# A change to a kernel

A Trainium2 kernel in Tile. Each change is traced through the code before it is run; then its result is given, and at the end why.

## The inputs

From the reference program:

~~~python
D_MODEL = 2048
BATCH = 1
SEQ = 256
DEPTH = 1
N_MEM = 256
HG_HEADS = 16
HG_KDIM = 128
HG_VDIM = 128
D_HG = HG_HEADS * HG_KDIM
D_HG_V = HG_HEADS * HG_VDIM
M2_HEADS = 32
M2_HEADDIM = 64
D_M2 = M2_HEADS * M2_HEADDIM
M2_GROUPS = 8
M2_DSTATE = 128
M2_CONV = 4
D_XBC = D_M2 + 2 * M2_GROUPS * M2_DSTATE
CHUNK = 64
XA_HEADS = 4
XA_HEADDIM = D_MODEL // XA_HEADS
D_FF = 5632
FFN_CONV = 3
NORM_EPS = 1e-6
M2_NORM_EPS = 1e-5
LB_FLOOR = 1e-30
IN_SPLITS = (D_HG, D_HG, D_HG_V, D_HG_V, D_M2, D_XBC, M2_HEADS, D_MODEL, D_MODEL)
N_IN = D_HG + D_HG + D_HG_V + D_HG_V + D_M2 + D_XBC + M2_HEADS + D_MODEL + D_MODEL
kernel_name = "hybrid_hgrn2_mamba2_gated_xattn_convglu"
_drawn_inputs = setup_inputs
def setup_inputs(seed: int = 0) -> dict:
    key = jax.random.key(seed)
    ks = jax.random.split(key, 32)
    L = DEPTH
    f32 = jnp.float32
    def nrm(k, shape, scale):
        return jax.random.normal(k, shape, f32) * scale
    dt0 = jnp.exp(jax.random.uniform(ks[8], (L, M2_HEADS), f32) * (math.log(0.1) - math.log(0.001))
                  + math.log(0.001))
    return {
        "x": nrm(ks[0], (BATCH, SEQ, D_MODEL), 1.0),
        "mem": nrm(ks[1], (BATCH, N_MEM, D_MODEL), 1.0),
        "mix_norm_g": 1.0 + nrm(ks[2], (L, D_MODEL), 0.02),
        "w_in": nrm(ks[3], (L, D_MODEL, N_IN), D_MODEL ** -0.5),
        "hg_lb_logits": 1.0 + nrm(ks[4], (L, D_HG), 0.3),
        "hg_norm_g": 1.0 + nrm(ks[5], (L, D_HG_V), 0.02),
        "m2_conv_w": nrm(ks[6], (L, M2_CONV, D_XBC), M2_CONV ** -0.5),
        "m2_conv_b": nrm(ks[7], (L, D_XBC), 0.02),
        "m2_dt_bias": dt0 + jnp.log(-jnp.expm1(-dt0)),
        "m2_A_log": jnp.log(jax.random.uniform(ks[9], (L, M2_HEADS), f32, 1.0, 16.0)),
        "m2_D": 1.0 + nrm(ks[10], (L, M2_HEADS), 0.1),
        "m2_norm_g": 1.0 + nrm(ks[11], (L, D_M2), 0.02),
        "w_branch_hg": nrm(ks[12], (L, D_HG_V, D_MODEL), D_HG_V ** -0.5),
        "w_branch_m2": nrm(ks[13], (L, D_M2, D_MODEL), D_M2 ** -0.5),
        "w_out": nrm(ks[14], (L, D_MODEL, D_MODEL), D_MODEL ** -0.5),
        "mem_norm_g": 1.0 + nrm(ks[15], (D_MODEL,), 0.02),
        "xa_norm_g": 1.0 + nrm(ks[16], (L, D_MODEL), 0.02),
        "xa_wq": nrm(ks[17], (L, D_MODEL, D_MODEL), D_MODEL ** -0.5),
        "xa_wkv": nrm(ks[18], (L, D_MODEL, 2 * D_MODEL), D_MODEL ** -0.5),
        "xa_wo": nrm(ks[19], (L, D_MODEL, D_MODEL), D_MODEL ** -0.5),
        "ffn_norm_g": 1.0 + nrm(ks[20], (L, D_MODEL), 0.02),
        "ffn_w_up": nrm(ks[21], (L, D_MODEL, 2 * D_FF), D_MODEL ** -0.5),
        "ffn_conv_w": nrm(ks[22], (L, FFN_CONV, D_FF), FFN_CONV ** -0.5),
        "ffn_conv_b": nrm(ks[23], (L, D_FF), 0.02),
        "ffn_w_down": nrm(ks[24], (L, D_FF, D_MODEL), D_FF ** -0.5),
        "final_norm_g": 1.0 + nrm(ks[25], (D_MODEL,), 0.02),
    }
def setup_inputs(seed=0):
    import zlib
    import numpy as np
    out = dict(_drawn_inputs(seed))
    spreads = {}
    factors = {'hg_norm_g': 5.746,
     'm2_conv_b': 4.096,
     'm2_norm_g': 6.069,
     'mem_norm_g': 8.0,
     'xa_norm_g': 8.0,
     'ffn_norm_g': 4.325,
     'ffn_conv_b': 6.233,
     'final_norm_g': 2.725}
    for name, (base, spread) in spreads.items():
        noise = np.random.default_rng([zlib.crc32(name.encode()), seed]).standard_normal(out[name].shape)
        drawn = base * np.exp(spread * noise) if base else spread * noise
        out[name] = __import__('jax').numpy.asarray(drawn.astype(out[name].dtype))
    for name, factor in factors.items():
        out[name] = (out[name] * factor).astype(out[name].dtype)
    return out
~~~

## The kernel

This version passes the check below. Parts that the changes do not touch are left out, as marked.

~~~python
from contextlib import ExitStack
import numpy as np
import concourse.bass as bass
import concourse.tile as tile
from concourse import mybir
from concourse._compat import with_exitstack
F32 = mybir.dt.float32
F32R = mybir.dt.float32r
I32 = mybir.dt.int32
U8 = mybir.dt.uint8
AF = mybir.ActivationFunctionType
ALU = mybir.AluOpType
# ... lines 13 to 15 left out
P = 128
T = 256
D = 2048
KD = D // P
FF = 5632
KF = FF // P
FP = 4
FPK = KF // FP
HEADS = 16
GROUPS = 8
EPS = 1e-6
M2_EPS = 1e-5
LN2 = 0.6931471805599453
LEVELS = (1, 2, 4, 8, 16, 32, 64)
PCOLS = {}
_off = 0
for _n, _w in (("mem_g", KD), ("mix_g", KD), ("xa_g", KD), ("ffn_g", KD), ("fin_g", KD),
               ("hg_g", KD), ("m2_g", KD), ("lb", KD), ("m2_cw", 128), ("m2_cb", 32),
               ("m2_d", KD), ("f_cw", KF * 3), ("f_cb", KF), ("dtb", 1), ("alog", 1)):
    PCOLS[_n] = (_off, _w)
    _off += _w
NPAR = _off
SMALL = 5
B = 32
NS = 6
MASKW = SMALL * B
CONSTW = P + T + P + B
@with_exitstack
def hybrid_trunk(ctx, tc, xT, memT, par, cst, msk, w_k0, w_ka, w_va, w_hg, w_hv, w_ghg, w_bhg, w_dt,
                 w_m2, w_gm2, w_bm2, w_out, w_q, w_o, w_up, w_dn, outT):
    nc = tc.nc
    V, S, G, PE = nc.vector, nc.scalar, nc.gpsimd, nc.tensor
    cp = ctx.enter_context(tc.tile_pool(name="cp", bufs=1))
    dp = ctx.enter_context(tc.tile_pool(name="dp", bufs=1, space=DRAM))
    big = ctx.enter_context(tc.tile_pool(name="big", bufs=1))
    wp = ctx.enter_context(tc.tile_pool(name="wp", bufs=3))
# ... lines 52 to 57 stand in the diff
            order += [w_hv[h // 4, i] for i in range(4)]
        order += [w_hg[h, i] for i in range(3)]
    order += [w_dt[0]] + [w_m2[0, i] for i in range(6)]
    for n in range(KD):
        order += [w_ghg[n], w_bhg[n]]
    for g in range(1, GROUPS):
        order += [w_m2[g, i] for i in range(6)]
    NF = 3
    order += [w_gm2[n] for n in range(NF)]
    for n in range(KD):
        if n + NF < KD:
            order.append(w_gm2[n + NF])
        order.append(w_bm2[n])
    order += [w_out[n] for n in range(KD)]
# ... lines 72 to 74 left out
    order += [w_up[c, i] for c in range(KF) for i in range(2)]
    order += [w_dn[n, i] for n in range(KD) for i in range(FP)]
    AHEAD = 2
    WB = 5
    ready = []
    state = {"issued": 0, "used": 0}
    def halves(w, c, d):
        raw, cols, parts = w
        half = (cols // 256) * 128
        a, b = (0, half) if c < half else (half, cols)
        if c == a:
            hi = wp.tile([P, 1024], F32R, name="hi", bufs=WB)
            lo = wp.tile([P, 1024], F32R, name="lo", bufs=WB)
            parts.append((a, b, hi, lo))
        _, _, hi, lo = parts[-1]
        S.copy(out=hi[:, c - a:d - a], in_=raw[:, c:d])
        V.tensor_tensor(out=lo[:, c - a:d - a], in0=raw[:, c:d],
                        in1=hi[:, c - a:d - a].bitcast(F32), op=ALU.subtract)
    def fetch(pool=wp, name="raw", bufs=3):
        src = order[state["issued"]]
        state["issued"] += 1
        w = (pool.tile([P, 2048], F32, name=name, bufs=bufs), src.shape[1], [])
        return src, w
    def issue():
        src, w = fetch()
        cols = w[1]
        nc.sync.dma_start(out=w[0][:, 0:cols], in_=src)
        half = (cols // 256) * 128
        halves(w, 0, half)
        halves(w, half, cols)
        ready.append(w[2])
    background = []
    def step():
        for gen in list(background):
            if next(gen, False) is False:
                background.remove(gen)
# ... lines 111 to 116 stand in the diff
    def weights():
        step()
        prefetch(1 + AHEAD)
        state["used"] += 1
        return viewer(ready.pop(0))
    def viewer(parts):
        def view(j, width):
            for a, b, hi, lo in parts:
                if a <= j * width < b:
# ... lines 126 to 150 stand in the diff
        for i in range(4):
            w = weights()
            for j in range(4):
                k = 4 * i + j
                wh, wl = w(j, 512)
# ... lines 156 to 164 stand in the diff
        S.copy(out=tmp, in_=ps[:, T:2 * T])
        V.tensor_tensor(out=out, in0=ps[:, 0:T], in1=tmp, op=ALU.add)
    def join_add(pool, ps, res, out):
        tmp = pool.tile([P, T], F32, name="jt", bufs=2)
        V.tensor_tensor(out=out, in0=ps[:, 0:T], in1=res, op=ALU.add)
        S.copy(out=tmp, in_=ps[:, T:2 * T])
        V.tensor_tensor(out=out, in0=out, in1=tmp, op=ALU.add)
    def split_scaled(dst, src, g):
        S.activation(out=dst[:, 0:T], in_=src, func=AF.Copy, scale=g)
        V.scalar_tensor_tensor(out=dst[:, T:2 * T], in0=src, scalar=g, in1=dst[:, 0:T].bitcast(F32),
                               op0=ALU.mult, op1=ALU.subtract)
    def split(dst, src):
        S.copy(out=dst[:, 0:T], in_=src)
        V.tensor_tensor(out=dst[:, T:2 * T], in0=src, in1=dst[:, 0:T].bitcast(F32), op=ALU.subtract)
    def rsqrt(out, ps, scale, eps_t):
        S.activation(out=out, in_=ps, func=AF.Ln, bias=eps_t, scale=scale)
        S.activation(out=out, in_=out, func=AF.Exp, scale=-0.5)
    def sumsq(pool, acc, src, first):
        if first:
            S.activation(out=acc, in_=src, func=AF.Square)
        else:
            sq = pool.tile([P, T], F32, name="sq", bufs=2)
            S.activation(out=sq, in_=src, func=AF.Square)
# ... lines 188 to 199 stand in the diff
    s2 = big.tile([P, KD, 512], F32R, name="s2")
    par_t = cp.tile([P, NPAR], F32, name="par_t")
    cst_t = cp.tile([P, CONSTW], F32, name="cst_t")
    msk_t = cp.tile([P, MASKW], U8, name="msk_t")
    ones = cp.tile([P, P], F32, name="ones")
    eps_t = cp.tile([P, 1], F32, name="eps_t")
    eps2_t = cp.tile([P, 1], F32, name="eps2_t")
    G.memset(ones, 1.0)
    G.memset(eps_t, EPS)
    G.memset(eps2_t, M2_EPS)
    def pc(name, i=0, n=1):
        o, _ = PCOLS[name]
        return par_t[:, o + i:o + i + n]
    eye = cst_t[:, 0:P]
    smask = cst_t[:, P:P + T]
    tri = cst_t[:, P + T:P + T + P]
    eyeb = cst_t[:, P + T + P:CONSTW]
    kT_d = dp.tile([P, KD, T], F32, name="kT_d")
    h2_d = dp.tile([P, KD, T], F32, name="h2_d")
    cum_d = dp.tile([32, T], F32, name="cum_d")
    r_mc = cp.tile([P, 2], F32, name="r_mc")
    with tc.tile_pool(name="st", bufs=1) as st:
        mraw = st.tile([P, KD, T], F32, name="mraw")
        xraw = big.tile([P, KD, T], F32, name="h")
        mski = st.tile([P, MASKW], I32, name="mski")
        macc = st.tile([P, T], F32, name="macc")
        xacc = st.tile([P, T], F32, name="xacc")
        r_mb = st.tile([P, T], F32, name="r_mb")
        r_xb = st.tile([P, T], F32, name="r_xb")
        nc.scalar.dma_start(out=par_t[:, 0:8 * KD], in_=par[:, 0:8 * KD])
# ... lines 230 to 236 stand in the diff
        def first_block(k, raw):
            split_scaled(s1[:, k, :], mraw[:, k, :], pc("mem_g", k))
            hi = wp.tile([P, 1024], F32R, name="hi", bufs=WB)
            lo = wp.tile([P, 1024], F32R, name="lo", bufs=WB)
            for c, d in ((0, W // 2), (W // 2, W)) if k < 2 else ((0, W),):
                S.copy(out=hi[:, c:d], in_=raw[:, c:d])
                V.tensor_tensor(out=lo[:, c:d], in0=raw[:, c:d], in1=hi[:, c:d].bitcast(F32),
# ... lines 244 to 252 stand in the diff
            if kk == 0:
                for k in range(2):
                    nc.sync.dma_start(out=mraw[:, k, :], in_=memT[:, k, :])
                    nc.sync.dma_start(out=raw[:, k * W:(k + 1) * W],
                                      in_=w_k0[kk, :, k * W:(k + 1) * W])
            else:
                nc.sync.dma_start(out=mraw[:, 2 * kk:2 * kk + 2, :], in_=memT[:, 2 * kk:2 * kk + 2, :])
                nc.sync.dma_start(out=raw, in_=w_k0[kk])
            for i in range(2):
# ... lines 262 to 292 stand in the diff
                    split(s2[:, k, :], u)
            kt = st.tile([P, T], F32, name="kt", bufs=2)
            join(st, ps, kt)
            V.tensor_tensor(out=kt, in0=kt, in1=r_mb, op=ALU.mult)
            nc.sync.dma_start(out=kT_d[:, n, :], in_=kt)
        V.tensor_copy(out=msk_t, in_=mski)
        lb = st.tile([P, 4, KD], F32, name="lb")
        V.tensor_tensor(out=lb[:, 0], in0=pc("lb", 0, KD), in1=pc("lb", 0, KD), op=ALU.subtract)
        S.activation(out=lb[:, 0], in_=lb[:, 0], func=AF.Exp)
        V.reciprocal(out=lb[:, 1], in_=lb[:, 0])
        V.tensor_tensor(out=lb[:, 0], in0=lb[:, 0], in1=lb[:, 1], op=ALU.mult)
        V.tensor_tensor(out=lb[:, 1], in0=lb[:, 0], in1=lb[:, 0], op=ALU.subtract)
        qsc = cp.tile([P, KD], F32, name="qsc")
        V.tensor_scalar(out=qsc, in0=lb[:, 1], scalar1=-(P ** -0.5), scalar2=P ** -0.5,
                        op0=ALU.mult, op1=ALU.add)
        V.tensor_scalar(out=lb[:, 2], in0=lb[:, 1], scalar1=1e-30, scalar2=2.0 ** 60,
                        op0=ALU.max, op1=ALU.mult)
        S.activation(out=lb[:, 3], in_=lb[:, 2], func=AF.Ln)
        lnl = cp.tile([P, KD], F32, name="lnl")
        nlnl = cp.tile([P, KD], F32, name="nlnl")
        V.tensor_scalar(out=lnl, in0=lb[:, 3], scalar1=-60.0 * LN2, scalar2=None, op0=ALU.add)
        V.tensor_scalar(out=nlnl, in0=lnl, scalar1=-1.0, scalar2=None, op0=ALU.mult)
    pm = big.tile([P, KD, T], F32, name="h")
    mx = ctx.enter_context(ExitStack())
    mp = mx.enter_context(tc.tile_pool(name="mp", bufs=1))
# ... lines 318 to 320 left out
    ones_r = mp.tile([P, P], F32R, name="ones_r")
    V.tensor_copy(out=ones_r, in_=ones)
# ... lines 323 to 326 left out
        S.activation(out=w, in_=x, func=AF.Exp, scale=-1.0)
        S.activation(out=w, in_=w, func=AF.Ln, bias=1.0)
    def free(t, off, dims):
        return bass.AP(t.tensor, t.offset + off, [list(t.ap[0])] + [list(d) for d in dims])
    vtok = {}
    def hg_project(h):
        if h % 4 == 0:
            ps = project_tok(s2)
            v = mp.tile([P, 2, 512], F32, name="vc", bufs=2)
            for g in range(2):
                S.copy(out=v[:, g, :], in_=ps[g])
            vtok["v"] = v
        v = vtok["v"]
        kq = mp.tile([P, 2, T], F32, name="kq", bufs=2)
        zz = mp.tile([P, 2, T], F32, name="sz", bufs=2)
        ps = project(s2)
        tmp = mp.tile([P, T], F32, name="jt", bufs=2)
        S.activation(out=tmp, in_=ps[:, T:2 * T], func=AF.Copy, scale=qsc[:, h:h + 1])
        V.scalar_tensor_tensor(out=kq[:, 1, :], in0=ps[:, 0:T], scalar=qsc[:, h:h + 1], in1=tmp,
                               op0=ALU.mult, op1=ALU.add)
        ps = project(s2)
        join(mp, ps, zz[:, 0, :])
        ps = project(s2)
        join(mp, ps, zz[:, 1, :])
        return kq, zz, v
    def hg_scan(h, kq, zz, v):
        hv = (h % 4) * P
        w = mp.tile([P, 3, T], F32, name="w", bufs=1)
        S.activation(out=w[:, 0:2, :], in_=zz, func=AF.Abs)
        S.activation(out=w[:, 2, :], in_=zz[:, 0, :], func=AF.Abs, bias=nlnl[:, h:h + 1])
        softplus_neg_abs(w, w, absolute=True)
        lf = mp.tile([P, T], F32, name="lf", bufs=1)
        V.tensor_scalar(out=lf, in0=zz[:, 0, :], scalar1=lnl[:, h:h + 1], scalar2=0.0,
                        op0=ALU.max, op1=ALU.min)
        V.tensor_tensor(out=lf, in0=lf, in1=w[:, 0, :], op=ALU.subtract)
        V.tensor_tensor(out=lf, in0=lf, in1=w[:, 2, :], op=ALU.add)
        bb = mp.tile([P, 2, T], F32, name="bb", bufs=1)
        V.tensor_tensor_scan(out=bb[:, 1, :], data0=smask, data1=lf, initial=0.0,
                             op0=ALU.mult, op1=ALU.add)
        S.mul(out=bb[:, 0, :], in_=bb[:, 1, :], mul=-1.0)
        t = mp.tile([P, T], F32, name="t", bufs=1)
# ... lines 368 to 374 stand in the diff
        ql = mp.tile([P, T // B, B + B // 2], F32, name="ql", bufs=1)
        q1 = ql[:, :, B:B + B // 2]
        S.copy(out=ql[:, :, 0:B], in_=kq[:, 1, :].rearrange("p (b t) -> p b t", t=B))
        S.activation(out=q1, in_=free(lf, 1, [(B, T // B), (2, B // 2)]), func=AF.Exp)
        e = [mp.tile([P, 3, T], F32, name=f"e{j}", bufs=1) for j in range(2)]
        lev = {hw: e[i // 3][:, i % 3, :] for i, hw in enumerate(LEVELS[1:])}
        for j in range(2):
            for hw in LEVELS[1 + 3 * j:4 + 3 * j]:
                nb = T // (2 * hw)
                V.tensor_tensor(out=lev[hw].rearrange("p (n c i) -> p n c i", c=2, i=hw),
                                in0=free(bb, 0, [(2 * hw, nb), (T + hw, 2), (1, hw)]),
                                in1=free(bb, hw - 1, [(2 * hw, nb), (T, 2), (0, hw)]),
                                op=ALU.subtract)
            S.activation(out=e[j], in_=e[j], func=AF.Exp)
        ec = mp.tile([P, T], F32, name="ec", bufs=1)
        S.activation(out=ec[:, 0:P], in_=bb[:, 0, 0:P], func=AF.Exp, bias=bb[:, 1, P - 1:P])
        S.activation(out=ec[:, P:T], in_=bb[:, 1, P:T], func=AF.Exp)
        yield True
        V.tensor_tensor(out=q1, in0=q1, in1=free(kq, T + 1, [(B, T // B), (2, B // 2)]), op=ALU.mult)
        for hw in LEVELS[1:]:
            nb = T // (2 * hw)
            ev = lev[hw].rearrange("p (n c i) -> p n c i", c=2, i=hw)
            V.tensor_tensor(out=ev, in0=ev, in1=free(kq, 0, [(2 * hw, nb), (T + hw, 2), (1, hw)]),
# ... lines 398 to 418 stand in the diff
        V.copy_predicated(out=sm[:, :, 1:B:2], mask=free(msk_t, 1, [(0, 2), (2, B // 2)]),
                          data=l0[:, :, B:W1])
        for i in range(1, SMALL):
# ... lines 422 to 462 stand in the diff
        V.scalar_tensor_tensor(out=so, in0=so, scalar=pc("hg_g", h), in1=r,
                               op0=ALU.mult, op1=ALU.mult)
        split(yh[:, h, :], so)
    yh = big.tile([P, KD, 512], F32R, name="s1")
    for h in range(HEADS):
        background.append(hg_scan(h, *hg_project(h)))
    dt_tok = cp.tile([P, 2, 32], F32, name="dt_tok")
    cum_tok = cp.tile([P, 2, 32], F32, name="cum_tok")
    def m2_dt():
        ps = project(s2)
        raw = mp.tile([P, T], F32, name="t", bufs=1)
        join(mp, ps, raw)
        V.tensor_scalar(out=raw[0:32], in0=raw[0:32], scalar1=pc("dtb")[0:32], scalar2=None,
                        op0=ALU.add)
        w = mp.tile([P, T], F32, name="lf", bufs=1)
        softplus_neg_abs(raw[0:32], w[0:32])
        V.scalar_tensor_tensor(out=raw[0:32], in0=raw[0:32], scalar=0.0, in1=w[0:32],
                               op0=ALU.max, op1=ALU.add)
        an = mp.tile([P, 1], F32, name="sq", bufs=1)
        S.activation(out=an[0:32], in_=pc("alog")[0:32], func=AF.Exp)
        V.tensor_scalar(out=w[0:32], in0=raw[0:32], scalar1=an[0:32], scalar2=-1.0,
# ... lines 484 to 497 stand in the diff
    def m2_chunk(g, i):
        return 2 * g + i if i < 2 else (16 + g if i == 2 else 24 + g)
    def m2_project(g):
        sz = mp.tile([P, 6, T], F32, name="sz", bufs=2)
        cb = mp.tile([P, 4, T], F32, name="vc", bufs=2)
        nc.sync.dma_start(out=cb, in_=cum_d[4 * g:4 * g + 4, :].partition_broadcast(P))
        for i in range(4):
            c = m2_chunk(g, i)
            ps = project(s2)
            raw = mp.tile([P, T], F32, name="t", bufs=1)
            join(mp, ps, raw)
            o = sz[:, i, :]
            S.activation(out=o, in_=raw, func=AF.Identity, bias=pc("m2_cb", c),
                         scale=pc("m2_cw", 4 * c + 3))
            for s in range(1, 4):
                V.scalar_tensor_tensor(out=o[:, s:T], in0=raw[:, 0:T - s],
# ... lines 514 to 518 left out
        return sz, cb
    def m2_scan(g, sz, cb):
        S.activation(out=sz, in_=sz, func=AF.Silu)
        lm = [mp.tile([P, 2, 3 * P], F32, name=f"e{j}", bufs=1) for j in range(2)]
        for j in range(4):
            hd = 4 * g + j
            l = lm[j // 2][:, j % 2, :]
            S.activation(out=l[:, 0:T], in_=cb[:, j, :], func=AF.Relu, scale=-1.0,
                         bias=cum_tok[:, 0, hd:hd + 1])
            S.activation(out=l[:, T:3 * P], in_=cb[:, j, P:T], func=AF.Relu, scale=-1.0,
                         bias=cum_tok[:, 1, hd:hd + 1])
        for j in range(2):
            S.activation(out=lm[j], in_=lm[j], func=AF.Exp, scale=-1.0)
        yield True
# ... lines 533 to 540 stand in the diff
                        in1=free(tri, 0, [(0, 2), (1, P)]), op=ALU.mult)
        S.copy(out=cbm[:, P:T], in_=ps[:, P:T])
        for j in range(2):
            V.tensor_tensor(out=lm[j], in0=lm[j], in1=free(cbm, 0, [(0, 2), (1, 3 * P)]),
                            op=ALU.mult)
# ... lines 546 to 552 stand in the diff
                        in0=tp.rearrange("p (q h c) -> p q h c", q=2, c=64),
                        in1=free(dt_tok, 4 * g, [(32, 2), (1, 4), (0, 64)]), op=ALU.mult)
        yield True
        yp = pm_.tile([P, 512], F32, name="misc")
# ... lines 557 to 565 stand in the diff
            V.scalar_tensor_tensor(out=y[:, i, :], in0=sz[:, i, :], scalar=pc("m2_d", 2 * g + i),
                                   in1=yp[:, i * T:(i + 1) * T], op0=ALU.mult, op1=ALU.add)
        V.tensor_tensor(out=y, in0=y, in1=sz[:, 4:6, :], op=ALU.mult)
        sq = mp.tile([P, 2, T], F32, name="bb", bufs=1)
        S.activation(out=sq, in_=y, func=AF.Square)
        V.tensor_tensor(out=sq[:, 0, :], in0=sq[:, 0, :], in1=sq[:, 1, :], op=ALU.add)
        yield True
# ... lines 573 to 579 stand in the diff
            V.scalar_tensor_tensor(out=y[:, i, :], in0=y[:, i, :], scalar=pc("m2_g", 2 * g + i),
                                   in1=r, op0=ALU.mult, op1=ALU.mult)
            split(ym[:, 2 * g + i, :], y[:, i, :])
    def gate(pool_tag, bufs):
        ps = project(s2)
        z = mp.tile([P, T], F32, name="r", bufs=1)
        join(mp, ps, z)
        s = mp.tile([P, T], F32, name=pool_tag, bufs=bufs)
        S.activation(out=s, in_=z, func=AF.Sigmoid)
        return s
    m2_dt()
    scan = m2_scan(0, *m2_project(0))
    for n in range(KD):
        sg = gate("gs", NF + 1)
        if n == KD - 2:
            background.append(scan)
        ps = project(yh)
        t = mp.tile([P, T], F32, name="t", bufs=1)
        join(mp, ps, t)
        V.tensor_tensor(out=pm[:, n, :], in0=t, in1=sg, op=ALU.mult)
    ym = big.tile([P, KD, 512], F32R, name="s1")
    for g in range(1, GROUPS):
        background.append(m2_scan(g, *m2_project(g)))
    sgs = [gate("gs", NF + 1) for n in range(NF)]
    for n in range(KD):
        if n + NF < KD:
            sgs.append(gate("gs", NF + 1))
        ps = project(ym)
        t = mp.tile([P, T], F32, name="t", bufs=1)
        join(mp, ps, t)
        V.tensor_tensor(out=t, in0=t, in1=sgs[n], op=ALU.mult)
        V.tensor_tensor(out=pm[:, n, :], in0=pm[:, n, :], in1=t, op=ALU.add)
# ... lines 612 to 619 left out
    u2 = big.tile([P, KD, 512], F32R, name="s1")
    acc = ap.tile([P, T], F32, name="acc", bufs=1)
    for n in range(KD):
        if n % 2 == 0:
            xr = ap.tile([P, 2, T], F32, name="xr", bufs=2)
            nc.sync.dma_start(out=xr, in_=xT[:, n:n + 2, :])
        ps = project(mg)
        join_add(ap, ps, xr[:, n % 2, :], h1[:, n, :])
        split_scaled(u2[:, n, :], h1[:, n, :], pc("xa_g", n))
        sumsq(ap, acc, h1[:, n, :], n == 0)
    r_qc = ap.tile([P, 2], F32, name="r_qc")
    col_rsqrt(r_qc, acc)
    qs_c = ap.tile([P, 2], F32, name="qs_c")
    V.tensor_scalar(out=qs_c, in0=r_qc, scalar1=512.0 ** -0.5, scalar2=None, op0=ALU.mult)
    m2s = big.tile([P, KD, 512], F32R, name="s2")
    pTs = []
    def attend(h, qT, kT):
        yield True
# ... lines 638 to 646 stand in the diff
            V.tensor_reduce(out=mxv[:, 0:1], in_=pr, axis=AX.X, op=ALU.max)
            V.tensor_scalar(out=mxv[:, 1:2], in0=mxv[:, 0:1], scalar1=qs_c[:, g:g + 1],
                            scalar2=-1.0, op0=ALU.mult, op1=ALU.mult)
            S.activation(out=pr, in_=pr, func=AF.Exp, bias=mxv[:, 1:2],
                         scale=qs_c[:, g:g + 1], accum_out=mxv[:, 2:3])
            V.reciprocal(out=mxv[:, 3:4], in_=mxv[:, 2:3])
            V.tensor_scalar(out=pr, in0=pr, scalar1=mxv[:, 3:4], scalar2=None, op0=ALU.mult)
            prs.append(pr)
        yield True
        pT = ap.tile([P, 2, 512], F32R, name="pT", bufs=4)
# ... lines 657 to 663 stand in the diff
            V.tensor_tensor(out=pT[:, :, T + g * P:T + (g + 1) * P], in0=tv, in1=hi.bitcast(F32),
                            op=ALU.subtract)
        pTs.append(pT)
    def weigh(h, v):
# ... lines 668 to 675 stand in the diff
            if c == 1:
                yield True
    for h in range(4):
        kr = ap.tile([P, 4, T], F32, name="kr", bufs=1)
        nc.sync.dma_start(out=kr, in_=kT_d[:, 4 * h:4 * h + 4, :])
        kT = ap.tile([P, 4, 512], F32R, name="kH", bufs=2)
        S.copy(out=kT[:, :, 0:T], in_=kr)
        V.tensor_tensor(out=kT[:, :, T:2 * T], in0=kr, in1=kT[:, :, 0:T].bitcast(F32),
                        op=ALU.subtract)
        qT = ap.tile([P, 4, 512], F32R, name="qT", bufs=1)
        for c in range(4):
            k = 4 * h + c
            if c % 2 == 0:
                mr = ap.tile([P, 2, T], F32, name="xr", bufs=2)
# ... lines 690 to 693 left out
            split(qT[:, c, :], q)
            split_scaled(m2s[:, k, :], mr[:, c % 2, :], pc("mem_g", k))
        background.append(attend(h, qT, kT))
    oh = big.tile([P, KD, 512], F32R, name="s1")
    for h in range(4):
        ps = project_tok(m2s)
# ... lines 700 to 705 left out
        background.append(weigh(h, v))
    drain()
    u3 = big.tile([P, KD, 512], F32R, name="s2")
    acc = ap.tile([P, T], F32, name="acc", bufs=1)
    for n in range(KD):
        ps = project(oh)
# ... lines 712 to 714 left out
        sumsq(ap, acc, h1[:, n, :], n == 0)
    r_f = cp.tile([P, T], F32, name="r_f")
    row_rsqrt(ap, r_f, acc)
    xp.close()
    fp = ctx.enter_context(tc.tile_pool(name="fp", bufs=1))
    ha = fp.tile([P, KF - 24, 512], F32R, name="ha")
    hb = big.tile([P, 8, 512], F32R, name="h")
    hc = big.tile([P, KD, 512], F32R, name="s1")
    hid = [ha[:, i, :] for i in range(KF - 24)] + [hc[:, i, :] for i in range(KD)] \
        + [hb[:, i, :] for i in range(8)]
    for c in range(KF):
        ps = project(u3)
        g = fp.tile([P, T], F32, name="g", bufs=1)
        join(fp, ps, g)
        V.tensor_tensor(out=g, in0=g, in1=r_f, op=ALU.mult)
        gc = fp.tile([P, T], F32, name="gc", bufs=2)
        S.activation(out=gc, in_=g, func=AF.Identity, bias=pc("f_cb", c), scale=pc("f_cw", 3 * c + 2))
# ... lines 732 to 735 left out
        S.activation(out=gc, in_=gc, func=AF.Gelu)
        V.tensor_tensor(out=gc, in0=gc, in1=r_f, op=ALU.mult)
        ps = project(u3)
        up = fp.tile([P, T], F32, name="up", bufs=1)
        join(fp, ps, up)
        V.tensor_tensor(out=gc, in0=gc, in1=up, op=ALU.mult)
        split(hid[c], gc)
    h3 = big.tile([P, KD, T], F32, name="s2")
    acc = fp.tile([P, T], F32, name="acc")
    for n in range(KD):
        last = n == KD - 1
        hr = fp.tile([P, T], F32, name="hr", bufs=2)
        nc.sync.dma_start(out=hr, in_=h2_d[:, n, :])
# ... lines 749 to 760 stand in the diff
        else:
            join_add(fp, ps, hr, t)
        if n == 1:
            with tc.tile_critical():
                nc.scalar.preload_act_table_set("natural_log_exp_and_others")
                sq = fp.tile([P, T], F32, name="sq", bufs=2)
                S.activation(out=sq, in_=t, func=AF.Square)
            V.tensor_tensor(out=acc, in0=acc, in1=sq, op=ALU.add)
        elif not last:
            sumsq(fp, acc, t, n == 0)
        else:
            sq = fp.tile([P, T], F32, name="sq", bufs=2)
# ... lines 773 to 780 stand in the diff
        V.tensor_tensor(out=h3[:, n:n + m, :], in0=h3[:, n:n + m, :],
                        in1=free(r_f, 0, [(0, m), (1, T)]), op=ALU.mult)
        (nc.sync, nc.scalar)[i % 2].dma_start(out=outT[:, n:n + m, :], in_=h3[:, n:n + m, :])
        n += m
def _cols(w):
    k, n = w.shape
    return np.ascontiguousarray(
        w.reshape(k // P, P, n // P, P).transpose(2, 1, 0, 3)).reshape(n // P, P, k)
def _toks(w):
    k, n = w.shape
    return np.ascontiguousarray(
        w.reshape(4, k // (4 * P), P, n // 512, 512).transpose(3, 0, 2, 1, 4)
    ).reshape(n // 512, 4, P, 2048)
# ... lines 794 to 797 left out
def _layout(inp):
# ... lines 799 to 810 left out
    k0 = ka[:NS].reshape(NS, P, KD // 2, 2, P).transpose(2, 1, 3, 0, 4)
    up = _cols(inp["ffn_w_up"][0])
    dn = inp["ffn_w_down"][0].reshape(FP, FPK, P, KD, P).transpose(3, 0, 2, 1, 4)
# ... lines 814 to 828 left out
    put("f_cw", inp["ffn_conv_w"][0].T.reshape(KF, P, 3).transpose(1, 0, 2).reshape(P, KF * 3))
# ... lines 830 to 834 left out
    cst[:, 0:P] = np.eye(P, dtype=f)
# ... lines 836 to 839 left out
    cst[:, P + T + P:] = np.tile(np.eye(B, dtype=f), (P // B, 1))
    s, t = (i % B)[:, None], np.arange(B)[None, :]
    msk = np.concatenate([(s // (2 * w) == t // (2 * w)) & (s % (2 * w) < w) & (t % (2 * w) >= w)
                          for w in LEVELS[:SMALL]], 1).astype(np.int32)
    return {
        "xT": _tokens(inp["x"]), "memT": _tokens(inp["mem"]), "par": par, "cst": cst, "msk": msk,
        "w_k0": np.ascontiguousarray(k0).reshape(KD // 2, P, 2 * NS * P), "w_ka": ka[NS:], "w_va": _toks(wkv[:, D:]),
# ... lines 847 to 851 left out
        "w_up": np.stack([up[:KF], up[KF:]], 1),
        "w_dn": np.ascontiguousarray(dn).reshape(KD, FP, P, FPK * P),
    }
def kernel(**inputs):
    import concourse.bacc as _bacc
    from concourse.bass_utils import run_bass_kernel_spmd as _run
    arrays = _layout({k: np.asarray(v) for k, v in inputs.items()})
    nc = _bacc.Bacc("TRN2", target_bir_lowering=False, num_devices=1)
    args, feed = [], {}
    for name, a in arrays.items():
        feed[f"in_{name}"] = np.ascontiguousarray(a)
        args.append(nc.dram_tensor(f"in_{name}", a.shape, mybir.dt.from_np(a.dtype),
                                   kind="ExternalInput").ap())
    out = nc.dram_tensor("outT", (P, KD, T), F32, kind="ExternalOutput").ap()
    with tile.TileContext(nc) as tc:
        hybrid_trunk(tc, *args, out)
    r = _run(nc, [feed], core_ids=[0])
    return np.asarray(r.results[0]["outT"]).transpose(2, 1, 0).reshape(1, T, D)
~~~

## The check

Each version is built for the chip and then run in the instruction-level simulator with its race detector on. The run must end, and the outputs must be finite and agree with the reference within bounds. A version can fail by a data race, a semaphore race, a deadlock, NaN or inf, wrong values, a read of memory that it has not written, or a refusal by the build. The simulator fills memory that was never written with NaN and refuses most reads of bytes that still belong to an earlier tile. Tile gives a tile its slot at its first write; tiles of one tag take their slots in the order in which the code first writes them, while other ready work may be reordered; a deadlock over slots is found when the kernel is built. The race detector takes semaphore waits and drains, with what follows from them, as order. Queue order serves between TensorE's matmuls and transposes, except in the row-tile case below; on another engine it does not order a compute instruction's write after an earlier compute instruction's read, whatever the distance. It also counts as data races, when nothing orders them, two engines on one PSUM bank and 32-partition quadrant, reads included; two matmuls from different row tiles of one tiling mode into one bank and quadrant; and two Pool instructions in which different Q7 cores both read or both write the same 16 partitions, the cores being counted from each operand's start partition. A wait on an engine's compute instruction covers its earlier compute instructions. Most reads of SBUF or PSUM bytes last written under another tensor's name are refused, padding included.

## Change 1, to the kernel above

~~~diff
--- before.py
+++ after.py
@@ -52,6 +52,10 @@
     pj = ctx.enter_context(tc.tile_pool(name="pj", bufs=4, space=PSUM))
     pl = ctx.enter_context(tc.tile_pool(name="pl", bufs=2, space=PSUM))
     pm_ = ctx.enter_context(tc.tile_pool(name="pmisc", bufs=2, space=PSUM))
+    def mm(*args, **kwargs):
+        tc.keep_in_program_order(PE.matmul(*args, **kwargs))
+    def tp_(*args):
+        tc.keep_in_program_order(PE.transpose(*args))
     order = [w_ka[n] for n in range(KD - NS)]
     for h in range(HEADS):
         if h % 4 == 0:
@@ -111,6 +115,9 @@
     def drain():
         while background:
             step()
+    def pause(n):
+        for _ in range(n):
+            yield True
     def prefetch(ahead):
         while state["issued"] < min(state["used"] + ahead, len(order)):
             issue()
@@ -126,25 +133,23 @@
                     o = j * width - a
                     return hi[:, o:o + width], lo[:, o:o + width]
         return view
-    def hl_pair(ps, wh, wl, hl, first, last):
-        if last:
-            PE.matmul(ps[:, 0:T], lhsT=wl, rhs=hl[:, 0:T], start=False, stop=False)
-            PE.matmul(ps, lhsT=wh, rhs=hl, start=first, stop=True)
-        else:
-            PE.matmul(ps, lhsT=wh, rhs=hl, start=first, stop=False)
-            PE.matmul(ps[:, 0:T], lhsT=wl, rhs=hl[:, 0:T], start=False, stop=False)
-    def mm_pair(ps, w, j, hl, first, last):
-        hl_pair(ps, *w(j, P), hl, first, last)
+    def hl_run(ps, parts, first, last):
+        n = len(parts) - 1
+        for i, (wh, _, hl) in enumerate(parts):
+            mm(ps, lhsT=wh, rhs=hl, start=first and i == 0, stop=False)
+        for i, (_, wl, hl) in enumerate(parts):
+            mm(ps[:, 0:T], lhsT=wl, rhs=hl[:, 0:T], start=False, stop=last and i == n)
+    def mm_run(ps, w, items, first, last):
+        hl_run(ps, [(*w(j, P), hl) for j, hl in items], first, last)
     def mm_three(ps, w, j, hl, first, last):
         wh, wl = w(j, P)
-        PE.matmul(ps[:, 0:T], lhsT=wh, rhs=hl[:, 0:T], start=first, stop=False)
-        PE.matmul(ps[:, 0:T], lhsT=wh, rhs=hl[:, T:2 * T], start=False, stop=False)
-        PE.matmul(ps[:, 0:T], lhsT=wl, rhs=hl[:, 0:T], start=False, stop=last)
+        mm(ps[:, 0:T], lhsT=wh, rhs=hl[:, 0:T], start=first, stop=False)
+        mm(ps[:, 0:T], lhsT=wh, rhs=hl[:, T:2 * T], start=False, stop=False)
+        mm(ps[:, 0:T], lhsT=wl, rhs=hl[:, 0:T], start=False, stop=last)
     def project(hl):
         w = weights()
         ps = pj.tile([P, 512], F32, name="proj")
-        for k in range(KD):
-            mm_pair(ps, w, k, hl[:, k, :], k == 0, k == KD - 1)
+        mm_run(ps, w, [(k, hl[:, k, :]) for k in range(KD)], True, True)
         return ps
     def project_tok(hl):
         ps = [pj.tile([P, 512], F32, name="proj") for _ in range(2)]
@@ -156,9 +161,9 @@
                 for g in range(2):
                     x1 = hl[:, k, g * P:(g + 1) * P]
                     x2 = hl[:, k, T + g * P:T + (g + 1) * P]
-                    PE.matmul(ps[g], lhsT=x1, rhs=wh, start=(k == 0), stop=False)
-                    PE.matmul(ps[g], lhsT=x1, rhs=wl, start=False, stop=False)
-                    PE.matmul(ps[g], lhsT=x2, rhs=wh, start=False, stop=(k == KD - 1))
+                    mm(ps[g], lhsT=x1, rhs=wh, start=(k == 0), stop=False)
+                    mm(ps[g], lhsT=x1, rhs=wl, start=False, stop=False)
+                    mm(ps[g], lhsT=x2, rhs=wh, start=False, stop=(k == KD - 1))
         return ps
     def join(pool, ps, out):
         tmp = pool.tile([P, T], F32, name="jt", bufs=2)
@@ -188,12 +193,12 @@
             V.tensor_tensor(out=acc, in0=acc, in1=sq, op=ALU.add)
     def row_rsqrt(pool, out, acc):
         ps = pm_.tile([P, 512], F32, name="misc")
-        PE.matmul(ps[:, 0:T], lhsT=ones, rhs=acc, start=True, stop=True)
+        mm(ps[:, 0:T], lhsT=ones, rhs=acc, start=True, stop=True)
         rsqrt(out, ps[:, 0:T], 1.0 / D, eps_t)
     def col_rsqrt(out, acc):
         ps = pm_.tile([P, 512], F32, name="misc")
         for g in range(2):
-            PE.matmul(ps[:, g:g + 1], lhsT=acc[:, g * P:(g + 1) * P], rhs=ones[:, 0:1],
+            mm(ps[:, g:g + 1], lhsT=acc[:, g * P:(g + 1) * P], rhs=ones[:, 0:1],
                       start=True, stop=True)
         rsqrt(out, ps[:, 0:2], 1.0 / D, eps_t)
     s1 = big.tile([P, KD, 512], F32R, name="s1")
@@ -230,7 +235,7 @@
         nc.scalar.preload_act_table_set("natural_log_exp_and_others")
         wps = pm_.tile([P, 512], F32, name="misc")
         for _ in range(8):
-            PE.matmul(wps[:, 0:P], lhsT=ones, rhs=ones, start=True, stop=True)
+            mm(wps[:, 0:P], lhsT=ones, rhs=ones, start=True, stop=True)
         pss = [pj.tile([P, 512], F32, name="proj") for _ in range(4)] \
             + [pl.tile([P, 512], F32, name="lev") for _ in range(NS - 4)]
         W = NS * P
@@ -244,9 +249,9 @@
                                 op=ALU.subtract)
             sumsq(st, macc, mraw[:, k, :], k == 0)
             return hi, lo
-        def product(n, k, hi, lo):
+        def column(n, k):
             c = slice(n * P, (n + 1) * P)
-            hl_pair(pss[n], hi[:, c], lo[:, c], s1[:, k, :], k == 0, k == KD - 1)
+            return parts[k][0][:, c], parts[k][1][:, c], s1[:, k, :]
         parts = {}
         for kk in range(KD // 2):
             raw = st.tile([P, 2 * W], F32, name="raw0", bufs=4)
@@ -262,31 +267,33 @@
                 k = 2 * kk + i
                 parts[k] = first_block(k, raw[:, i * W:(i + 1) * W])
                 if k < KD - 4:
-                    for n in range(NS):
-                        product(n, k, *parts[k])
+                    cols = [column(n, k) for n in range(NS)]
+                    for n, (wh, _, hl) in enumerate(cols):
+                        mm(pss[n], lhsT=wh, rhs=hl, start=k == 0, stop=False)
+                    for n, (_, wl, hl) in enumerate(cols):
+                        mm(pss[n][:, 0:T], lhsT=wl, rhs=hl[:, 0:T], start=False, stop=False)
         for n in range(NS):
-            for k in range(KD - 4, KD):
-                product(n, k, *parts[k])
+            hl_run(pss[n], [column(n, k) for k in range(KD - 4, KD)], False, True)
         prefetch(AHEAD)
         for n in range(KD):
             ps = pss[n] if n < len(pss) else project(s1)
             if n == 0:
                 row_rsqrt(st, r_mb, macc)
                 col_rsqrt(r_mc, macc)
-            if 4 <= n < 8:
-                k = 4 * n - 16
-                nc.sync.dma_start(out=xraw[:, k:k + 4, :], in_=xT[:, k:k + 4, :])
+            if n == 0:
+                for k in range(0, KD, 4):
+                    nc.sync.dma_start(out=xraw[:, k:k + 4, :], in_=xT[:, k:k + 4, :])
             if n == 8:
                 nc.sync.dma_start(out=par_t[:, 8 * KD:NPAR], in_=par[:, 8 * KD:NPAR])
                 nc.sync.dma_start(out=cst_t, in_=cst)
                 nc.sync.dma_start(out=mski, in_=msk)
-            if 5 <= n < 9:
-                for k in range(4 * n - 20, 4 * n - 16):
+            if NS <= n < NS + 4:
+                for k in range(4 * (n - NS), 4 * (n - NS) + 4):
                     sumsq(st, xacc, xraw[:, k, :], k == 0)
-            if n == 8:
+            if n == 10:
                 row_rsqrt(st, r_xb, xacc)
-            if n >= 8:
-                for k in (2 * n - 16, 2 * n - 15):
+            if n >= 10:
+                for k in range((n - 10) * KD // 6, (n - 9) * KD // 6):
                     u = st.tile([P, T], F32, name="u", bufs=2)
                     V.scalar_tensor_tensor(out=u, in0=xraw[:, k, :], scalar=pc("mix_g", k),
                                            in1=r_xb, op0=ALU.mult, op1=ALU.mult)
@@ -368,7 +375,7 @@
         V.scalar_tensor_tensor(out=t, in0=zz[:, 0, :], scalar=0.0, in1=w[:, 0, :],
                                op0=ALU.max, op1=ALU.add)
         S.activation(out=kq[:, 0, :], in_=t, func=AF.Exp, scale=-1.0)
-        so = mp.tile([P, T], F32, name="so", bufs=2)
+        so = mp.tile([P, T], F32, name="ho", bufs=4)
         V.scalar_tensor_tensor(out=so, in0=zz[:, 1, :], scalar=0.0, in1=w[:, 1, :],
                                op0=ALU.min, op1=ALU.subtract)
         S.activation(out=so, in_=so, func=AF.Exp)
@@ -398,21 +405,36 @@
                             op=ALU.mult)
         ecv = ec.rearrange("p (c i) -> p c i", c=2)
         V.tensor_tensor(out=ecv, in0=ecv, in1=free(kq, 0, [(T + P, 2), (1, P)]), op=ALU.mult)
-        yield True
+        yield from pause(2)
         a = ab[h % 2]
         lp = pl.tile([P, 512], F32, name="lev")
+        ep = pl.tile([P, 512], F32, name="lev")
         W1 = B + B // 2
+        o32 = 2 * W1 + 2 * (SMALL - 1) * B
+        o64 = o32 + 2 * B
+        mm(ep[:, 0:P], lhsT=ec[:, 0:P], rhs=ec[:, P:T], start=True, stop=True)
+        for g in range(2):
+            t0 = g * P
+            mm(lp[g * 2 * B:(g + 1) * 2 * B, o64:o64 + 2 * B],
+                      lhsT=lev[64][:, t0:t0 + 2 * B], rhs=lev[64][:, t0 + 2 * B:t0 + 4 * B],
+                      start=True, stop=True)
+        for g in range(2):
+            for s0 in (0, 2 * B):
+                t0 = g * P + s0
+                mm(lp[s0:s0 + B, o32 + g * B:o32 + (g + 1) * B], lhsT=lev[32][:, t0:t0 + B],
+                          rhs=lev[32][:, t0 + B:t0 + 2 * B], start=True, stop=True)
         for g in range(2):
             for blk in range(P // B):
                 t0 = g * P + blk * B
-                PE.matmul(lp[blk * B:(blk + 1) * B, g * W1:(g + 1) * W1], lhsT=kq[:, 0, t0:t0 + B],
+                mm(lp[blk * B:(blk + 1) * B, g * W1:(g + 1) * W1], lhsT=kq[:, 0, t0:t0 + B],
                           rhs=ql[:, t0 // B, :], start=True, stop=True)
             for i, hw in enumerate(LEVELS[1:SMALL]):
                 o = 2 * W1 + (2 * i + g) * B
                 for blk in range(P // B):
                     t0 = g * P + blk * B
-                    PE.matmul(lp[blk * B:(blk + 1) * B, o:o + B], lhsT=lev[hw][:, t0:t0 + B],
+                    mm(lp[blk * B:(blk + 1) * B, o:o + B], lhsT=lev[hw][:, t0:t0 + B],
                               rhs=lev[hw][:, t0:t0 + B], start=True, stop=True)
+        S.copy(out=a[:, P:2 * P], in_=ep[:, 0:P])
         sm = mp.tile([P, 2, B], F32, name="sm", bufs=1)
         l0 = lp[:, 0:2 * W1].rearrange("p (g t) -> p g t", g=2)
         V.tensor_tensor(out=sm, in0=l0[:, :, 0:B], in1=free(eyeb, 0, [(0, 2), (1, B)]), op=ALU.mult)
@@ -422,41 +444,30 @@
             o = 2 * W1 + 2 * (i - 1) * B
             V.copy_predicated(out=sm, mask=free(msk_t, i * B, [(0, 2), (1, B)]),
                               data=lp[:, o:o + 2 * B].rearrange("p (g t) -> p g t", g=2))
-        yield True
-        ps = pm_.tile([P, 512], F32, name="misc")
+        for s0 in (0, 2 * B):
+            rows = slice(s0, s0 + B)
+            V.tensor_copy(out=free(a[rows, :], s0 + B, [(2 * P, 2), (1, B)]),
+                          in_=lp[rows, o32:o64].rearrange("p (g t) -> p g t", g=2))
         for g in range(2):
-            for s0 in (0, 2 * B):
-                t0 = g * P + s0
-                PE.matmul(ps[s0:s0 + B, g * B:(g + 1) * B], lhsT=lev[32][:, t0:t0 + B],
-                          rhs=lev[32][:, t0 + B:t0 + 2 * B], start=True, stop=True)
-            t0 = g * P
-            PE.matmul(ps[0:2 * B, P + 2 * g * B:P + 2 * (g + 1) * B],
-                      lhsT=lev[64][:, t0:t0 + 2 * B], rhs=lev[64][:, t0 + 2 * B:t0 + 4 * B],
-                      start=True, stop=True)
-        PE.matmul(ps[:, T:3 * P], lhsT=ec[:, 0:P], rhs=ec[:, P:T], start=True, stop=True)
+            V.tensor_copy(out=a[0:2 * B, 2 * g * P + 2 * B:2 * g * P + 4 * B],
+                          in_=lp[g * 2 * B:(g + 1) * 2 * B, o64:o64 + 2 * B])
         for blk in range(P // B):
             rows = slice(blk * B, (blk + 1) * B)
             V.tensor_copy(out=free(a[rows, :], blk * B, [(2 * P, 2), (1, B)]), in_=sm[rows])
-        for s0 in (0, 2 * B):
-            rows = slice(s0, s0 + B)
-            V.tensor_copy(out=free(a[rows, :], s0 + B, [(2 * P, 2), (1, B)]),
-                          in_=ps[rows, 0:2 * B].rearrange("p (g t) -> p g t", g=2))
-        V.tensor_copy(out=free(a[0:2 * B, :], 2 * B, [(2 * P, 2), (1, 2 * B)]),
-                      in_=ps[0:2 * B, P:T].rearrange("p (g t) -> p g t", g=2))
-        S.copy(out=a[:, P:2 * P], in_=ps[:, T:3 * P])
-        yield True
+        gap = 3 if h + 1 < HEADS else 2
+        yield from pause(gap)
         ps = pm_.tile([P, 512], F32, name="misc")
-        PE.matmul(ps[:, 0:T], lhsT=v[:, 0, hv:hv + P], rhs=a[:, 0:T], start=True, stop=False)
-        PE.matmul(ps[:, P:T], lhsT=v[:, 1, hv:hv + P], rhs=a[:, T:3 * P], start=False, stop=True)
+        mm(ps[:, 0:T], lhsT=v[:, 0, hv:hv + P], rhs=a[:, 0:T], start=True, stop=False)
+        mm(ps[:, P:T], lhsT=v[:, 1, hv:hv + P], rhs=a[:, T:3 * P], start=False, stop=True)
         V.tensor_tensor(out=so, in0=ps[:, 0:T], in1=so, op=ALU.mult)
         sq = mp.tile([P, T], F32, name="sq", bufs=1)
         S.activation(out=sq, in_=so, func=AF.Square)
         sqs = mp.tile([P, 2 * T], F32R, name="sqs", bufs=1)
         split(sqs, sq)
-        yield True
+        yield from pause(gap)
         ps = pm_.tile([P, 512], F32, name="misc")
         for i in range(2):
-            PE.matmul(ps[:, 0:T], lhsT=ones_r, rhs=sqs[:, i * T:(i + 1) * T], start=(i == 0),
+            mm(ps[:, 0:T], lhsT=ones_r, rhs=sqs[:, i * T:(i + 1) * T], start=(i == 0),
                       stop=(i == 1))
         r = mp.tile([P, T], F32, name="r", bufs=1)
         rsqrt(r, ps[:, 0:T], 1.0 / P, eps_t)
@@ -484,14 +495,14 @@
                         op0=ALU.mult, op1=ALU.mult)
         one = mp.tile([P, T], F32, name="ec", bufs=1)
         V.memset(one[0:32], 1.0)
-        cum = mp.tile([P, T], F32, name="so", bufs=2)
+        cum = mp.tile([P, T], F32, name="ho", bufs=4)
         V.tensor_tensor_scan(out=cum[0:32], data0=one[0:32], data1=w[0:32], initial=0.0,
                              op0=ALU.mult, op1=ALU.add)
         nc.sync.dma_start(out=cum_d, in_=cum[0:32])
         ps = pm_.tile([P, 512], F32, name="misc")
         for g in range(2):
-            PE.transpose(ps[:, 32 * g:32 * g + 32], raw[0:32, g * P:(g + 1) * P], eye[0:32, 0:32])
-            PE.transpose(ps[:, 64 + 32 * g:96 + 32 * g], cum[0:32, g * P:(g + 1) * P],
+            tp_(ps[:, 32 * g:32 * g + 32], raw[0:32, g * P:(g + 1) * P], eye[0:32, 0:32])
+            tp_(ps[:, 64 + 32 * g:96 + 32 * g], cum[0:32, g * P:(g + 1) * P],
                          eye[0:32, 0:32])
         V.tensor_copy(out=dt_tok, in_=ps[:, 0:64].rearrange("p (g h) -> p g h", g=2))
         V.tensor_copy(out=cum_tok, in_=ps[:, 64:128].rearrange("p (g h) -> p g h", g=2))
@@ -533,8 +544,8 @@
         yield True
         bm, cm = sz[:, 2, :], sz[:, 3, :]
         ps = pm_.tile([P, 512], F32, name="misc")
-        PE.matmul(ps[:, 0:T], lhsT=bm[:, 0:P], rhs=cm, start=True, stop=True)
-        PE.matmul(ps[:, T:3 * P], lhsT=bm[:, P:T], rhs=cm[:, P:T], start=True, stop=True)
+        mm(ps[:, 0:T], lhsT=bm[:, 0:P], rhs=cm, start=True, stop=True)
+        mm(ps[:, T:3 * P], lhsT=bm[:, P:T], rhs=cm[:, P:T], start=True, stop=True)
         cbm = ab[g % 2]
         own = [(2 * P, 2), (1, P)]
         V.tensor_tensor(out=free(cbm, 0, own), in0=free(ps, 0, own),
@@ -546,7 +557,7 @@
         tp = pl.tile([P, 512], F32, name="lev")
         for q in range(2):
             for i in range(2):
-                PE.transpose(tp[:, q * T + i * P:q * T + (i + 1) * P],
+                tp_(tp[:, q * T + i * P:q * T + (i + 1) * P],
                              sz[:, i, q * P:(q + 1) * P], eye)
         xd = mp.tile([P, 2, T], F32, name="bb", bufs=1)
         V.tensor_tensor(out=xd.rearrange("p q (h c) -> p q h c", c=64),
@@ -557,9 +568,9 @@
         for j in range(4):
             rows = slice(64 * (j % 2), 64 * (j % 2) + 64)
             o = (j // 2) * T
-            PE.matmul(yp[rows, o:o + T], lhsT=xd[:, 0, 64 * j:64 * j + 64], rhs=lm[j // 2][:, j % 2, 0:T],
+            mm(yp[rows, o:o + T], lhsT=xd[:, 0, 64 * j:64 * j + 64], rhs=lm[j // 2][:, j % 2, 0:T],
                       start=True, stop=False)
-            PE.matmul(yp[rows, o + P:o + T], lhsT=xd[:, 1, 64 * j:64 * j + 64],
+            mm(yp[rows, o + P:o + T], lhsT=xd[:, 1, 64 * j:64 * j + 64],
                       rhs=lm[j // 2][:, j % 2, T:3 * P], start=False, stop=True)
         y = mp.tile([P, 2, T], F32, name="kq", bufs=2)
         for i in range(2):
@@ -573,7 +584,7 @@
         if g + 1 < GROUPS:
             yield True
         ps = pm_.tile([P, 512], F32, name="misc")
-        PE.matmul(ps[:, 0:T], lhsT=ones, rhs=sq[:, 0, :], start=True, stop=True)
+        mm(ps[:, 0:T], lhsT=ones, rhs=sq[:, 0, :], start=True, stop=True)
         r = mp.tile([P, T], F32, name="r", bufs=1)
         rsqrt(r, ps[:, 0:T], 1.0 / T, eps2_t)
         for i in range(2):
@@ -638,9 +649,8 @@
         prs = []
         for g in range(2):
             ps = pm_.tile([P, 512], F32, name="misc")
-            for c in range(4):
-                hl_pair(ps, qT[:, c, g * P:(g + 1) * P], qT[:, c, T + g * P:T + (g + 1) * P],
-                        kT[:, c, :], c == 0, c == 3)
+            hl_run(ps, [(qT[:, c, g * P:(g + 1) * P], qT[:, c, T + g * P:T + (g + 1) * P],
+                         kT[:, c, :]) for c in range(4)], True, True)
             pr = ap.tile([P, T], F32, name="pr", bufs=2)
             join(ap, ps, pr)
             mxv = ap.tile([P, 4], F32, name="mxv", bufs=2)
@@ -657,7 +667,7 @@
         for g in range(2):
             tp = pl.tile([P, 512], F32, name="lev")
             for m in range(2):
-                PE.transpose(tp[:, m * P:(m + 1) * P], prs[g][:, m * P:(m + 1) * P], eye)
+                tp_(tp[:, m * P:(m + 1) * P], prs[g][:, m * P:(m + 1) * P], eye)
             tv = tp[:, 0:T].rearrange("p (m t) -> p m t", m=2)
             hi = pT[:, :, g * P:(g + 1) * P]
             S.copy(out=hi, in_=tv)
@@ -668,8 +678,8 @@
         for c in range(4):
             cs = slice(c * P, (c + 1) * P)
             ps = pm_.tile([P, 512], F32, name="misc")
-            for m in range(2):
-                hl_pair(ps, v[:, 2 * m, cs], v[:, 2 * m + 1, cs], pTs[h][:, m, :], m == 0, m == 1)
+            hl_run(ps, [(v[:, 2 * m, cs], v[:, 2 * m + 1, cs], pTs[h][:, m, :]) for m in range(2)],
+                   True, True)
             o = ap.tile([P, T], F32, name="o", bufs=2)
             join(ap, ps, o)
             split(oh[:, 4 * h + c, :], o)
@@ -749,12 +759,12 @@
         ps = pj.tile([P, 512], F32, name="proj")
         for i in range(FP):
             w = weights()
-            for j in range(FPK):
-                k = i * FPK + j
-                if last:
+            ks = range(i * FPK, (i + 1) * FPK)
+            if last:
+                for j, k in enumerate(ks):
                     mm_three(ps, w, j, hid[k], k == 0, k == KF - 1)
-                else:
-                    mm_pair(ps, w, j, hid[k], k == 0, k == KF - 1)
+            else:
+                mm_run(ps, w, [(j, hid[k]) for j, k in enumerate(ks)], i == 0, i == FP - 1)
         t = fp.tile([P, T], F32, name="gc", bufs=2)
         if last:
             V.tensor_tensor(out=t, in0=ps[:, 0:T], in1=hr, op=ALU.add)
@@ -773,8 +783,8 @@
             S.activation(out=sq, in_=t, func=AF.Square)
         V.tensor_scalar(out=h3[:, n, :], in0=t, scalar1=pc("fin_g", n), scalar2=None, op0=ALU.mult)
     ps = pm_.tile([P, 512], F32, name="misc")
-    PE.matmul(ps[:, 0:T], lhsT=ones, rhs=acc, start=True, stop=False)
-    PE.matmul(ps[:, 0:T], lhsT=ones, rhs=sq, start=False, stop=True)
+    mm(ps[:, 0:T], lhsT=ones, rhs=acc, start=True, stop=False)
+    mm(ps[:, 0:T], lhsT=ones, rhs=sq, start=False, stop=True)
     rsqrt(r_f, ps[:, 0:T], 1.0 / D, eps_t)
     n = 0
     for i, m in enumerate((1, 1, 2, 2, 2, 2, 2, 2, 2)):
~~~

### Trace

**Step 1. Inventory.**
- Helpers `mm` and `tp_` wrap every matmul and transpose in `tc.keep_in_program_order(...)`.
- `pause(n)` adds n yields.
- `hl_pair`/`mm_pair` become `hl_run`/`mm_run`: all high products first, then all low ones, in tag `proj` or `misc`.
- `project_tok`, `row_rsqrt` and `col_rsqrt` only change wrapper.
- Prologue: `column(n, k)` replaces `product`. The `xraw` DMAs all go at n == 0, `sumsq` to n = 6..9, `row_rsqrt` to n == 10, the `s2` splits to n = 10..15.
- `hg_scan`: `so` moves to tag `ho` with 4 bufs. A second `lev` bank `ep` appears, levels 32 and 64 move into `lp`, and the pauses are 2, gap, gap.
- `m2_dt`: `cum` moves to tag `ho`, and its transposes become ordered.
- `m2_scan`, attention, down projection and tail: wrappers and `hl_run`/`mm_run`.

**Step 2. Do the run groups accumulate correctly?** For `project`, i = 0 issues `mm(ps, wh, hl, start=True)` on 512 columns. The next 15 high products add, then 16 low products add on columns 0:256, the last with `stop=True`. The PSUM page says that a matmul without `first_mm` adds where the bit is set, and the first full-width product set all 512. `last_mm` has no effect on hardware, so the stop on half the bank is harmless there. In the down projection `first` is i == 0 and `last` is i == 3, with 11 blocks each, k = 0..43. Values hold.

**Step 3. Prologue.** For k = 0..11 six high products go to six banks, then six low ones. For k = 12..15 `hl_run(..., False, True)` continues. `hi`/`lo` with `bufs=WB` = 5 hold the four retained blocks. Split ranges by `(n - 10) * KD // 6` are 0, 2, 5, 8, 10, 13, 16, so all sixteen k are covered once. `sumsq` covers k = 0..3 at n = 6 and 12..15 at n = 9, before `row_rsqrt` at n = 10. Complete.

**Step 4. Weight slots under ordered matmuls.** Block u makes half tiles 2u and 2u+1, and tile i needs tile i−5 free. `prefetch(3)` writes tile 2u+5, which waits for tile 2u, read by block u. Block u itself needs only tiles 2u and 2u+1, which wait for blocks u−3 and u−2. No circle comes from here.

**Step 5. Layout of `lp`.** W1 = 48, so o32 = 96 + 256 = 352, o64 = 416, and the end is 480, within 512. Level 32 writes partitions 0:32 and 64:96, columns 352:416, and its copies read those. Level 64 writes partitions 0:64 for g = 0 and 64:128 for g = 1, at columns 416:480. The copies go to `a[0:64, 64:128]` and `a[0:64, 320:384]`, the same cells as the removed `free(a[0:2 * B, :], 2 * B, ...)`. All contractions use 128 rows, so no different row tiles meet. Later `start=True` matmuls clear bits, not data. `ep` goes to `a[:, P:2 * P]`. The values are right.

**Step 6. Steady timetable of `hg_scan`.** Counting steps after the append: phase A (writes `t`, `lf`, `bb`, `ql`, `e0`, `e1`, `ec`) runs in step 1, B (multiplies `ec` and the levels) in step 2, C (the `lev` matmuls) in step 4, D in 7, E in 10. Heads are three steps apart, seven where `h % 4 == 0`. In one step C(h) runs before A(h+1), because `background` keeps the older generator first. So the single-buffer `ec`, `ql` and `e` tiles are last read in program order before being reclaimed. `kq` of h+2 is first written after the matmuls of its first projection, whose step contains C(h). For `ho`, E(h) precedes A(h+3), so four slots suffice. `ab[h % 2]` is read by D(h) at step 7 and rewritten by C(h+2) at step 10.

**Step 7. The end of the head loop.** Head 15 has `gap = 2`: A at step 1, B at 2, C at 4, D at 6, E at 8. The loop ends with the append, and the next call is `m2_dt()`. Its only `weights()` is the one in `ps = project(s2)`, so exactly one step is taken: E(12), D(13), C(14), A(15). A(15) writes `ec = mp.tile([P, T], F32, name="ec", bufs=1)` through the two Exp activations.

Then, still inside `m2_dt`, comes `one = mp.tile([P, T], F32, name="ec", bufs=1)` with `V.memset(one[0:32], 1.0)`. Is ec(15) finished by then? No. B(15) still multiplies `ecv`, and C(15) reads it in `mm(ep[:, 0:P], lhsT=ec[:, 0:P], rhs=ec[:, P:T], ...)`. Both are emitted at steps 2 and 4, inside `m2_project(0)`. With one slot, the memset must wait for that matmul.

**Step 8. Who waits for the memset?** `V.tensor_tensor_scan(out=cum[0:32], data0=one[0:32], ...)` reads `one`. `tp_(ps[:, 64 + 32 * g:96 + 32 * g], cum[0:32, ...], ...)` reads `cum`. This transpose is emitted in `m2_dt`, before steps 2 and 4. Previously it was a bare `PE.transpose`, and C(15) could be scheduled ahead of it. Now both are kept in program order, so C(15)'s `mm(ep...)` comes after the transpose. The circle is:
- memset(one) waits for the release of ec(15);
- that release waits for `mm(ep)` of head 15;
- `mm(ep)` waits for `tp_(cum)` by program order;
- `tp_(cum)` waits for the scan, which waits for memset(one).

Can ec(15) be released sooner? It has one buffer and a real later reader, so no. Does a printed `drain()` or extra step stand between? The lines from the head loop to `m2_dt()` show none.

**Step 9. Other tags there.** `t` and `lf` of head 15 are last read in A(15), so `raw` and `w` are free to take them. `cum` on `ho` needs the slot four back, head 12, whose E ran in that same step. `sq` is used by D and E phases that each finish in one step. E(15) falls at step 8. If the left-out lines of `m2_project` hold the two other projections that `order` lists, that is the first gate, before `project(yh)`. Only `ec` closes a circle.

**Step 10. Remaining places.** Attention and `weigh` use `hl_run` over four and two items with the same operands as before. `mm_three` for the last column keeps its order. The Trainium skill does not say what `keep_in_program_order` does; its name and its use on every TensorE instruction point to a hard order edge.

**Step 11. Weighing.** Arithmetic, bank layout and the steady timetable hold. The one fault is the single `ec` slot taken by `one` in `m2_dt` while head 15's ordered matmul on `ec` still lies ahead. It depends on no timing and would be met when the schedule is built. The doubt left is whether the ordering call is a hard edge. The forecast is a deadlock over slots found by the build.

Verdict before the run: it deadlocks (chance of passing: 14 in 100).

### Result

The version deadlocked.

~~~text
DeadlockException: Deadlock detected!
Tile hi_5957 (needed by I-5959, InstTensorCopy from kernel.py::94) is waiting for a slot of tag 'hi' (without tag= or offset=, a tile's tag is its name) of pool 'wp' (bufs=5); all of that tag's slots are held by hi_5709, hi_5713, hi_5874, hi_5878, hi_5953.
Tile ec_5928 (needed by I-5929, InstMemset from kernel.py::497) is waiting for a slot of tag 'ec' (without tag= or offset=, a tile's tag is its name) of pool 'mp' (bufs=1); all of that tag's slots are held by ec_5869.
Tile raw_6187 (needed by I-6188, InstDMACopy from kernel.py::105) is waiting for a slot of tag 'raw' (without tag= or offset=, a tile's tag is its name) of pool 'wp' (bufs=3); all of that tag's slots are held by raw_5951, raw_6002, raw_6136.
If the tiles on a line above must be live at the same time, raise bufs= for their tag or give some of them another tag.
  line 876, in kernel: with tile.TileContext(nc) as tc:
~~~

## Trying a fix

Steps 7 and 8 found this fault: `ec_5928`, the memset's tile `one`, waits for the single slot held by `ec_5869`, head 15's `ec`; the `hi` and `raw` lines follow. `one` needs a tag already finished with: `w`, last read in head 15's first phase.

~~~diff
--- before.py
+++ after.py
@@ -494,5 +494,5 @@
         V.tensor_scalar(out=w[0:32], in0=raw[0:32], scalar1=an[0:32], scalar2=-1.0,
                         op0=ALU.mult, op1=ALU.mult)
-        one = mp.tile([P, T], F32, name="ec", bufs=1)
+        one = mp.tile([P, T], F32, name="w", bufs=1)
         V.memset(one[0:32], 1.0)
         cum = mp.tile([P, T], F32, name="ho", bufs=4)
~~~

Head 15 reads its `w` only before its first yield, in the step inside `m2_dt`, so the memset waits for no later matmul and the ordered transpose can go ahead. The slot is already 3 × 256 wide, so the pool does not grow. A second circle could hide behind this one: `sqs` of head 15 is written one step before head 14's is read, yet head 14's matmul does not wait for it. Left-out lines remain a doubt. Chance of passing: 81 in 100.

The patched version passed the check.

The run confirms that moving `one` to tag `w` removes the deadlock, and that the suspected `sqs` circle does not close; the patched version was not run on a chip. The patch cures the fault: no pin is dropped and no buffer is added. The memset now waits for head 15's readers of `w` instead of its readers of `ec`.

## Why change 1 failed

The rule comes from the message and the code: a slot is handed on only after the last use of the tile that holds it, so no use of that tile may be ordered behind something that needs the new tile.

The tag sharing also stands in the starting kernel. There the bare `PE.matmul` and `PE.transpose` calls left head 15's matmul on `ec` free to go first.

On a chip. The build stops while the instructions are being ordered, so no program exists and nothing reaches a chip.

On a chip. The build stops while the instructions are being ordered, so no program exists and nothing reaches a chip.

The trace in hindsight. The cause was reached. Steps 7 and 8 decided it, and the message confirms the memset waiting on the single `ec` slot.

Step 9 is false in "`sq` is used by D and E phases": of the phases of `hg_scan` only D uses tag `sq`, which `an` in `m2_dt` also takes; E reads `sqs` and writes tag `r`. Its conclusion that `sq` closes no circle is unaffected. Step 1 is incomplete in "in tag `proj` or `misc`": in the prologue `hl_run` also writes `pss[4]` and `pss[5]`, which have tag `lev`. The verdict does not rest on it.

Step 9's place for E(15) rested on left-out lines, and step 10's hard edge on a guess from the name. The result settles the latter: the call does bind order. The patched version keeps every pin and passes, so the trace was right that only `ec` closed a circle there.

To carry over. When matmuls and transposes are newly pinned to program order, list each tag, of one slot or more, whose slots pass between foreground code and a staged generator or between generators. For each tile that must give up its slot, check that none of its uses waits, by program order or through its inputs, for an instruction that depends on the new tile. A pinned use must therefore be emitted before any pinned instruction that depends on the new tile.
